# A change to a kernel

A Trainium2 kernel in raw Bass. Each change is traced through the code before it is run; then its result is given, and at the end why.

## The inputs

From the reference program:

~~~python
D_MODEL = 1024
BATCH = 1
SEQ = 128
DEPTH = 2
DEC_BATCH = 1
DEC_SEQ = 512
PAST_LEN = 128
GRID_W = 64
D_MIX = D_MODEL
D_ATTN = D_MIX // 2
D_CONV = D_MIX - D_ATTN
N_HEADS = 4
HEAD_DIM = D_ATTN // (2 * N_HEADS)
V_DIM = 2 * HEAD_DIM
CONV_W = 3
D_FF = 2816
ROPE_BASE = 10000.0
EPS = 1e-6
Q_BLOCK = 128
N_MOD = 6
D_IN = 3 * D_ATTN + 3 * D_CONV
SPLITS = (D_ATTN, 2 * D_ATTN, 3 * D_ATTN, 3 * D_ATTN + D_CONV, 3 * D_ATTN + 2 * D_CONV)
kernel_name = 'hybrid_diffattn_shortconv_dit_step'
_drawn_inputs = setup_inputs
def setup_inputs(seed: int = 0) -> dict:
    key = jax.random.key(seed)
    ks = jax.random.split(key, 24)
    f32 = jnp.float32
    nrm = lambda k, shape, s: jax.random.normal(k, shape, f32) * s
    return {
        'x_prompt': nrm(ks[0], (BATCH, SEQ, D_MODEL), 1.0),
        'x_sample': nrm(ks[1], (DEC_BATCH, DEC_SEQ, D_MODEL), 1.0),
        'cache_k': nrm(ks[2], (DEC_BATCH, DEPTH, PAST_LEN, N_HEADS, 2, HEAD_DIM), 1.0),
        'cache_v': nrm(ks[3], (DEC_BATCH, DEPTH, PAST_LEN, N_HEADS, V_DIM), 1.0),
        'c': nrm(ks[4], (DEC_BATCH, D_MODEL), 1.0),
        'c_ctx': nrm(ks[5], (D_MODEL,), 1.0),
        'w_mod': nrm(ks[6], (DEPTH, D_MODEL, N_MOD * D_MODEL), D_MODEL ** -0.5),
        'b_mod': nrm(ks[7], (DEPTH, N_MOD * D_MODEL), 0.02),
        'norm1_g': 1.0 + nrm(ks[8], (DEPTH, D_MODEL), 0.02),
        'w_in': nrm(ks[9], (DEPTH, D_MODEL, D_IN), D_MODEL ** -0.5),
        'q_norm_g': 1.0 + nrm(ks[10], (DEPTH, HEAD_DIM), 0.02),
        'k_norm_g': 1.0 + nrm(ks[11], (DEPTH, HEAD_DIM), 0.02),
        'lambda_q1': nrm(ks[12], (DEPTH, HEAD_DIM), 0.1),
        'lambda_k1': nrm(ks[13], (DEPTH, HEAD_DIM), 0.1),
        'lambda_q2': nrm(ks[14], (DEPTH, HEAD_DIM), 0.1),
        'lambda_k2': nrm(ks[15], (DEPTH, HEAD_DIM), 0.1),
        'subln_g': 1.0 + nrm(ks[16], (DEPTH, V_DIM), 0.02),
        'conv_w': nrm(ks[17], (DEPTH, CONV_W, D_CONV), CONV_W ** -0.5),
        'conv_norm_g': 1.0 + nrm(ks[18], (DEPTH, D_CONV), 0.02),
        'w_out': nrm(ks[19], (DEPTH, D_MIX, D_MODEL), D_MIX ** -0.5),
        'norm2_g': 1.0 + nrm(ks[20], (DEPTH, D_MODEL), 0.02),
        'w_up': nrm(ks[21], (DEPTH, D_MODEL, 2 * D_FF), D_MODEL ** -0.5),
        'ffn_conv_w': nrm(ks[22], (DEPTH, CONV_W, 2 * D_FF), CONV_W ** -0.5),
        'w_down': nrm(ks[23], (DEPTH, D_FF, D_MODEL), D_FF ** -0.5),
    }
def setup_inputs(seed=0):
    import zlib
    import numpy as np
    out = dict(_drawn_inputs(seed))
    spreads = {}
    factors = {'norm1_g': 2.932,
     'q_norm_g': 8.0,
     'lambda_q1': 3.171,
     'lambda_q2': 4.166,
     'lambda_k2': 5.615,
     'subln_g': 6.35,
     'conv_norm_g': 5.401,
     'norm2_g': 3.163}
    for name, (base, spread) in spreads.items():
        noise = np.random.default_rng([zlib.crc32(name.encode()), seed]).standard_normal(out[name].shape)
        drawn = base * np.exp(spread * noise) if base else spread * noise
        out[name] = __import__('jax').numpy.asarray(drawn.astype(out[name].dtype))
    for name, factor in factors.items():
        out[name] = (out[name] * factor).astype(out[name].dtype)
    return out
~~~

## The kernel

This version passes the check below. Parts that the changes do not touch are left out, as marked.

~~~python
import math
from contextlib import ExitStack
import concourse.bass as bass
import numpy as np
from concourse import mybir
F32 = mybir.dt.float32
F32R = mybir.dt.float32r
ALU = mybir.AluOpType
ACT = mybir.ActivationFunctionType
AX = mybir.AxisListType
ds = bass.ds
P = 128
D = 1024
KT = D // P
DEPTH = 2
SEQ, DEC, PAST = 128, 512, 128
NH, HD, VD = 4, 64, 128
D_ATTN = D_CONV = 512
FF = 2816
NMOD = 6
GRID_W = 64
EPS = 1e-6
SCALE = HD ** -0.5
T = 644
HALF = T // 2
C_PROMPT, C_SAMPLE = 1, 130
TOK_TILES = [C_PROMPT] + [C_SAMPLE + P * i for i in range(DEC // P)]
NT = len(TOK_TILES)
PIECES = [(C_PROMPT, SEQ, 0, C_PROMPT, 0), (C_SAMPLE, HALF - C_SAMPLE, 0, C_SAMPLE, 1),
          (HALF, C_SAMPLE + DEC - HALF, 1, 0, 1)]
TILE_CUTS = [(t, max(c0, h * HALF) - c0, min(c0 + P, (h + 1) * HALF) - max(c0, h * HALF), h, max(c0 - h * HALF, 0))
             for t, c0 in enumerate(TOK_TILES) for h in range(2) if max(c0, h * HALF) < min(c0 + P, (h + 1) * HALF)]
B_RMS = [(5, 6), (5, 6), (3, 4)]
B_SUM, C_SUM = 6, 400
N_KEY = PAST + DEC
TILE_SEQ = [0] + [1] * (DEC // P)
K_PROMPT, K_PAST, K_SAMPLE = 0, SEQ, SEQ + PAST
UC = 256
SLOT = KT * UC
QC, KH = 512, KT // 2
C_U, O_U, G_U = 6, 12, 16
N_SPLIT = 18
SPLIT_SLOT = N_SPLIT // 2
# ... lines 44 to 51 stand in the diff
BLK = KH * P
DW = 2 * P
MOD_PRE = 8
MOD_LAYER = 24
RAW_SLOT = N_SPLIT // 2
RAW_PRE = 0
MOD_PRE_G, MOD_LAYER_G = MOD_PRE // 2, MOD_LAYER // 2
NORM1, MIXN = 2 * KT, 2 * 4
NORMED = NORM1 + MIXN
LAG = 3
QUAD = 32
LAST = DEPTH - 1
POOL_FULL = 2
GAP_A = [10] * LAST + [6]
def load_order(l):
    order = []
    for n in range(2, N_SPLIT):
        if l == LAST and n == O_U + 2:
            order.append(("gap", 0))
        order.append(("split", n))
        if 3 <= n < 7:
            order.append(("pair", n - 1))
        elif l < LAST and n >= O_U + 2:
            order.append(("pair", n - O_U + 4))
    if l < LAST:
        order.append(("gap", 0))
    return order
ORDER = [load_order(l) for l in range(DEPTH)]
def pair_home(l, h):
    if h == GAP_A[l] + 1:
        return "x"
    return "t" if h >= 6 and h % 2 == 0 else "p"
def pair_landed(l, h):
    homes = [(i, j) for i in range(DEPTH) for j in range(2, GAP_A[i] + 2) if pair_home(i, j) == pair_home(l, h)]
    return 32 * (homes.index((l, h)) + 1)
B11, B12, B21, B22, T1, T2, T3 = range(7)
T4 = B12
BANKS = [(0, 1, 2), (3, 4, 5)]
B_GATE = [[(0, 1), (5, 6)], [(2, 3), (4, 7)]]
def chunk_of(g):
    return max(c for c in range(len(CHUNKS)) if CH0[c] <= g)
def s_gates(c):
    return [g for g in range(CH0[c], CH0[c] + CHUNKS[c]) if g not in CLASSIC]
def bank_set(g):
    step = sum(len(s_gates(c)) - 1 for c in range(chunk_of(g)))
    return (step + g - s_gates(chunk_of(g))[0]) % 2
def down_banks(c, m):
    last = bank_set(s_gates(c)[-1])
    other = BANKS[1 - last][0:2]
    return [other, (2, 5), BANKS[last][0:2]][m % 3]
def a22_block(g):
    return 7 - (g - s_gates(chunk_of(g))[0]) % 2
def s1_block(g):
    return (8, 1)[(g - s_gates(chunk_of(g))[0]) % 2]
S_GATES = [g for g in range(N_GATE) if g not in CLASSIC]
def su(l, g):
    return S_LAYER * l + S_GATES.index(g)
def loaded(l, g, b):
    if b >= 6 or b == 1:
        return 16 * (sum(b in (a22_block(j), s1_block(j)) for j in S_GATES) * l
                     + sum(b in (a22_block(j), s1_block(j)) for j in S_GATES if j <= g))
    return 16 * (su(l, g) + 1)
def summed(l, g):
    return 16 * (su(l, g) + 1)
def dm(l, c, m):
    return 8 * (len(CHUNKS) * l + c) + m
def dq(l, c, q):
    return 2 * (len(CHUNKS) * l + c) + q // 2
V_BMOD, V_N1, V_N2, V_CONV, V_CNG, V_SUB, V_FFN = 0, 48, 56, 64, 76, 80, 128
V_FT = 2 * FF // P
V_N = V_FFN + 3 * V_FT
ROUNDS = NH * NT
# ... lines 124 to 130 stand in the diff
MOD_BANK = 7
PRE_SLOT = {0: 0, 4: 2, 1: 1, 5: 3, 2: 4, 6: 5, 3: 6, 7: 7}
def mod_bank(l, h):
    return 2 if l is not None and h == GAP_A[l] + 1 else MOD_BANK
def sum_bank(l, h):
    return 4 if l and h == 1 else mod_bank(l, h)
LAM_INIT = [0.8 - 0.6 * math.exp(-0.3 * i) for i in range(DEPTH)]
def hybrid_step(nc, x_prompt, x_sample, cache_k, cache_v, c_sample, c_ctx, w_mod, b_mod, norm1_g, w_in, q_norm_g,
                k_norm_g, lambda_q1, lambda_k1, lambda_q2, lambda_k2, subln_g, conv_w, conv_norm_g, w_out,
                norm2_g, w_up, ffn_conv_w, w_down, ident_in, rope_in, y_prompt, y_sample, new_k, new_v):
    ctx = ExitStack()
    with ctx:
        def sb(name, shape, dt=F32, scope=None):
            return (scope or ctx).enter_context(nc.sbuf_tensor(name, shape, dt))
        def sem(name):
            return ctx.enter_context(nc.semaphore(name))
        x = sb("x", [P, KT, T])
        raw_all = sb("raw_all", [P, 9 * BLK])
        early = ExitStack()
        pre_w = sb("pre_w", [P, MOD_PRE // 2, SLOT], scope=early)
        early.close()
        w_hi = sb("w_hi", [P, 2, SLOT], F32R)
        w_lo = sb("w_lo", [P, 2, SLOT], F32R)
        rms5 = sb("rms5", [P, NT])
        rms5b = sb("rms5b", [P, NT])
        ssq = sb("ssq", [P, T])
        sq = sb("sq", [P, T])
        diag = sq
        tmp = sb("tmp", [P, 2, T])
        ident = sb("ident", [P, P])
        ones = sb("ones", [P, P])
        junk = sb("junk", [P, VD])
        rope = sb("rope", [P, 2, 4, HD])
        vecs = sb("vecs", [P, DEPTH, V_N])
        modv = sb("modv", [P, NMOD, KT, 2])
        gain = sb("gain", [P, KT, 2])
        cT = sb("cT", [P, KT, QUAD])
        mod_row = sb("mod_row", [P, 2 * UC])
        qkg = sb("qkg", [P, 2, DEPTH, HD])
        neglam = sb("neglam", [P, DEPTH])
        lam_s = sb("lam_s", [P, 4])
        eps = sb("eps", [P, 1])
        st8 = sb("st8", [P, 2, 8])
        mx = sb("mx", [P, 2, 2])
        nbias = sb("nbias", [P, 2, 2])
        sums = sb("sums", [P, 2, 2])
        rec = sb("rec", [P, 2, 2])
        ssq_o = sb("ssq_o", [P, ROUNDS])
        vrow = sb("vrow", [P, DEPTH, 3, P], scope=early)
        crow = sb("crow", [P, P], scope=early)
        brow = sb("brow", [1, 768], scope=early)
        lamb = sb("lamb", [P, 4, DEPTH, HD], scope=early)
        lamp = sb("lamp", [P, 2, DEPTH, HD], scope=early)
        xsq = sb("xsq", [P, NT, D], scope=early)
        early.close()
        mix = ExitStack()
        h_hi = sb("h_hi", [P, KT, T], F32R, scope=mix)
        h_lo = sb("h_lo", [P, KT, T], F32R, scope=mix)
        first = ExitStack()
        mod_q = sb("mod_q", [P, 4, SLOT], scope=first)
        first.close()
        aT = sb("aT", [P, N_KEY], scope=mix)
        rope_q = sb("rope_q", [P, 2, 2, 4, HD], scope=mix)
        qT = sb("qT", [P, NH, NT * P], scope=mix)
        kT = sb("kT", [P, NH, K_SAMPLE + DEC], scope=mix)
        v = sb("v", [P, 6, D_ATTN], scope=mix)
        pair = ExitStack()
        mod_p = sb("mod_p", [P, 2, SLOT], scope=pair)
        pair.close()
        cgb = sb("cgb", [P, 2, T], scope=mix)
        tap = tmp
        y = sb("y", [P, 4, T], scope=mix)
        sb("pair_rest", [P, 2 * SLOT - 6 * T], scope=mix)
        norm = ExitStack()
        hn = sb("hn", [P, 4, T], scope=norm)
        norm.close()
        prep = ExitStack()
        qraw = sb("qraw", [P, 2, D_ATTN], scope=prep)
        qn = sb("qn", [P, NT, D_ATTN], scope=prep)
        rt = sb("rt", [P, 2, D_ATTN], scope=prep)
        kc = sb("kc", [P, D_ATTN], scope=prep)
        prep.close()
        stage = ExitStack()
        xin = sb("xin", [P, NT, D], scope=stage)
        stage.close()
        att = ExitStack()
        probs = sb("probs", [P, 2, 2, N_KEY], scope=att)
        o = sb("o", [P, ROUNDS, VD], scope=att)
        att.close()
        mix.close()
        last_out = ExitStack()
        yo = sb("yo", [P, NT, D], scope=last_out)
        last_out.close()
        mlp = ExitStack()
        hc_hi = sb("hc_hi", [P, KH, 4, HALF], F32R, scope=mlp)
        hc_lo = sb("hc_lo", [P, KH, 4, HALF], F32R, scope=mlp)
        early_gap = ExitStack()
        mod_t = sb("mod_t", [P, 2, SLOT], scope=early_gap)
        early_gap.close()
        ht_hi = sb("ht_hi", [P, KH, 3, HALF], F32R, scope=mlp)
        ht_lo = sb("ht_lo", [P, KH, 3, HALF], F32R, scope=mlp)
        gap = ExitStack()
        mod_x = sb("mod_x", [P, 2, SLOT], scope=gap)
        gap.close()
        ub = sb("ub", [P, 2, T], scope=mlp)
        cen = tmp
        gt = sb("gt", [P, T], scope=mlp)
        s1 = sb("s1", [P, HALF], scope=mlp)
        u2 = sb("u2", [P, HALF], scope=mlp)
        p5 = sb("p5", [P, HALF], scope=mlp)
        ub_held = sb("ub_held", [P, 2, T], scope=mlp)
        plain = ExitStack()
# ... lines 243 to 249 stand in the diff
        probsT = ps[:, 5:7, :].rearrange("p b n -> p (b n)")
        tmp_h = tmp[:, :, :].rearrange("p a (b n) -> p (a b) n", n=HALF)
        xf = x[:, :, :].rearrange("p t n -> p (t n)")
        raw = raw_all[:, 0:2 * SLOT].rearrange("p (b n) -> p b n", b=2)
        raw_f = raw_all[:, :]
        raw_b = raw_all[:, :].rearrange("p (b n) -> p b n", n=BLK)
        whi_f, wlo_f = (t[:, :, :].rearrange("p b n -> p (b n)") for t in (w_hi, w_lo))
        whi_b, wlo_b = (t.rearrange("p (b n) -> p b n", n=BLK) for t in (whi_f, wlo_f))
        hb_hi, hb_lo = (t[:, :, :, :].rearrange("p k s n -> p k (s n)") for t in (hc_hi, hc_lo))
        hfv = hfull[:, :, :].rearrange("p k (h n) -> p k h n", h=2)
        mf = modv[:, :, :, :].rearrange("p v t s -> p (v t s)")
        raw_full = [sem("raw_full0"), sem("raw_full1")]
        pre_full = [sem("pre_full%d" % u) for u in range(MOD_PRE)]
        hi_done = [sem("hi_done0"), sem("hi_done1")]
        split_full = [sem("split_full0"), sem("split_full1")]
        unit_done = [sem("unit_done0"), sem("unit_done1")]
        mod_used = sem("mod_used")
        row_read, modT_full, mod_ready = sem("row_read"), sem("modT_full"), sem("mod_ready")
        c_in, small_in, rows_in, rope_full, xp_in, kv_in, out_done = (
            sem(s) for s in ("c_in", "small_in", "rows_in", "rope_full", "xp_in", "kv_in", "out_done"))
        part_in = [sem("part_in0"), sem("part_in1")]
        part_hi, part_lo = sem("part_hi"), sem("part_lo")
        id_in, rows_copied, halves_ready = sem("id_in"), sem("rows_copied"), sem("halves_ready")
        xs_in = [sem("xs_in0"), sem("xs_in1")]
        bank3_first = sem("bank3_first")
        sq_added, y_out = sem("sq_added"), sem("y_out")
        const_ready, silu_c, setup_full, setup_read = (sem("const_ready"), sem("silu_c"), sem("setup_full"),
                                                       sem("setup_read"))
        lam_ready, lam_exp, cT_ready = sem("lam_ready"), sem("lam_exp"), sem("cT_ready")
        xT_full, xT_read = sem("xT_full"), sem("xT_read")
        x_ready, sq_ready, ssq_ready = sem("x_ready"), sem("sq_ready"), sem("ssq_ready")
        stat_full, rms_ready = sem("stat_full"), sem("rms_ready")
        sum_ready = sem("sum_ready")
        diag_ready, rb_full = sem("diag_ready"), sem("rb_full")
        tmp_ready, hh_ready, h_ready = sem("tmp_ready"), sem("hh_ready"), sem("h_ready")
        qkv_full, qkv_read, qsq_ready, qsum_ready, qrms_ready, qk_ready, qkT_full, qkT_read, v_ready = (
            sem(s) for s in ("qkv_full", "qkv_read", "qsq_ready", "qsum_ready", "qrms_ready", "qk_ready",
                             "qkT_full", "qkT_read", "v_ready"))
        nk_out = sem("nk_out")
        conv_full, cg_read, xb_read = sem("conv_full"), sem("cg_read"), sem("xb_read")
        qk_full, max_ready, exp_done, a_ready, aT_full, aT_ready, pv_full, o_read = (
            sem(s) for s in ("qk_full", "max_ready", "exp_done", "a_ready", "aT_full", "aT_ready", "pv_full",
                             "o_read"))
        orms_ready, on_ready, oT_full, oT_hi, oT_read, mix_ready = (
            sem(s) for s in ("orms_ready", "on_ready", "oT_full", "oT_hi", "oT_read", "mix_ready"))
        out_full = sem("out_full")
        xr_ready, hh2_ready, h2_ready, tsum_ready, thi_ready, t_ready = (
            sem(s) for s in ("xr_ready", "hh2_ready", "h2_ready", "tsum_ready", "thi_ready", "t_ready"))
        modq_full, v_in = [sem("modq_full%d" % u) for u in range(4)], sem("v_in")
        modx_full, modt_full, modp_full = sem("modx_full"), sem("modt_full"), sem("modp_full")
        hf_ready, hp_ready, tap0_ready = sem("hf_ready"), sem("hp_ready"), sem("tap0_ready")
        blk_full = [sem("blk_full%d" % b) for b in range(9)]
        sum_full = {b: sem("sum_full%d" % b) for b in (1, 2, 4)}
        sum5_ready = sem("sum5_ready")
        up_hi = [sem("up_hi%d" % i) for i in range(4)]
        up_lo = [sem("up_lo%d" % i) for i in range(4)]
        dn_full, dn_hi, dn_lo = ([sem("%s%d" % (s, i)) for i in range(2)] for s in ("dn_full", "dn_hi", "dn_lo"))
        prod_done, gate_read = sem("prod_done"), sem("gate_read")
        s1_ready, p5_ready, u2_ready = sem("s1_ready"), sem("p5_ready"), sem("u2_ready")
        c11_ready, c12_ready, c21_ready, c22_ready = (sem(s) for s in ("c11_ready", "c12_ready", "c21_ready",
                                                                       "c22_ready"))
        cen_ready, taps_ready, silu_ready, gm_ready, gh_ready, g_ready = (
            sem(s) for s in ("cen_ready", "taps_ready", "silu_ready", "gm_ready", "gh_ready", "g_ready"))
        dn_done, dn_read = sem("dn_done"), sem("dn_read")
# ... lines 314 to 330 left out
        def _(sp):
# ... lines 332 to 367 left out
            for l in range(DEPTH):
# ... lines 369 to 388 left out
                    return (l, j + 8) if j < 16 else (l + 1, j - 16)
                def mod_pair(h):
                    if h == 6:
                        sp.wait_ge(o_read, ROUNDS * (l + 1))
                    elif h == 7:
                        sp.wait_ge(mix_ready, MIXN * (l + 1))
                    else:
                        free_of_mod(2 * h - (2 if h > 7 else 0))
                    buf, full = (mod_t, modt_full) if pair_home(l, h) == "t" else (mod_p, modp_full)
                    for i in range(2):
                        layer, unit = mod_source(2 * h + i)
                        sp.dma_start(buf[:, i, :].rearrange("p (t n) -> p t n", n=UC),
                                     w_mod_v[:, layer * KT:(layer + 1) * KT, unit * UC:(unit + 1) * UC]
                                     ).then_inc(full, 16)
                def gap_first():
                    sp.wait_ge(o_read, ROUNDS * (l + 1))
                    if l < LAST:
                        free_of_mod(2 * 9)
                    for i in range(2):
                        layer, unit = mod_source(2 * GAP_A[l] + i)
                        sp.dma_start(mod_t[:, i, :].rearrange("p (t n) -> p t n", n=UC),
                                     w_mod_v[:, layer * KT:(layer + 1) * KT, unit * UC:(unit + 1) * UC]
                                     ).then_inc(modt_full, 16)
                def gap_second():
                    sp.wait_ge(mix_ready, MIXN * (l + 1))
                    for i in range(2):
                        layer, unit = mod_source(2 * GAP_A[l] + 2 + i)
                        sp.dma_start(mod_x[:, i, :].rearrange("p (t n) -> p t n", n=UC),
                                     w_mod_v[:, layer * KT:(layer + 1) * KT, unit * UC:(unit + 1) * UC]
                                     ).then_inc(modx_full, 16)
                if l:
                    sp.wait_ge(dn_lo[1], dq(l - 1, len(CHUNKS) - 1, 3) + 1)
                    split_unit(1)
                for kind, n in ORDER[l]:
                    if l == 0 and (kind, n) == ("split", 3):
                        sp.wait_ge(mod_used, 6)
                        first_mods(0, (0, 1))
                    elif l == 0 and (kind, n) == ("pair", 2):
                        sp.wait_ge(mod_used, 8)
                        first_mods(0, (2, 3))
                    if kind == "gap":
                        gap_first()
                    elif kind == "pair":
                        mod_pair(n)
                    else:
                        free_of_split(n - 2)
                        if n < G_U:
                            split_unit(n)
                        else:
                            gate_unit(n % 2, CLASSIC[n - G_U])
                if l < LAST:
                    free_of_mod(2 * 10)
                gap_second()
                def free_of_slot0():
                    free_of_split(G_U)
                def block(b, row, half, g):
                    sp.dma_start(raw_f[:, BLK * b:BLK * (b + 1)].rearrange("p (t n) -> p t n", n=P),
                                 w_up_v[:, l * KT + KH * half:l * KT + KH * (half + 1),
                                        row * FF + g * P:row * FF + (g + 1) * P]).then_inc(blk_full[b], 16)
                def up_blocks(g):
                    n, c = su(l, g), chunk_of(g)
                    i = g - s_gates(c)[0]
                    if i >= 2:
                        sp.wait_ge(up_lo[3], n - 1)
                    elif c == 0:
# ... lines 454 to 459 stand in the diff
                        sp.wait_ge(sum_full[2], 16 * (n - 1))
                    elif i == 0 and n:
                        sp.wait_ge(up_lo[0], n)
                        sp.wait_ge(sum_full[2], 16 * n)
                    elif c == 0 and i:
                        free_of_slot0()
                    block(s1_block(g), 1, 0, g)
                    if i:
                        sp.wait_ge(up_lo[0], n)
                        sp.wait_ge(sum_full[4], 16 * n)
                    elif c == 0:
                        free_of_slot0()
                    else:
                        sp.wait_ge(dn_lo[0], dq(l, c - 1, 2) + 1)
                    block(0, 0, 0, g)
                    if i:
                        sp.wait_ge(up_lo[1], n)
                        sp.wait_ge(sum5_ready, n)
                    block(2, 0, 0, g)
                    block(3, 0, 1, g)
                    if i:
                        sp.wait_ge(up_lo[2], n)
                    elif c:
                        sp.wait_ge(dn_lo[1], dq(l, c - 1, 3) + 1)
                    block(4, 1, 0, g)
                    block(5, 0, 1, g)
                def down_block(c, q):
                    last = s_gates(c)[-1]
                    if q == 0:
                        sp.wait_ge(up_lo[1], su(l, last) + 1)
                        for b in (2, 4):
                            sp.wait_ge(sum_full[b], summed(l, last))
                        sp.wait_ge(sum5_ready, su(l, last) + 1)
                    elif q == 1:
                        sp.wait_ge(up_lo[3], su(l, last) + 1)
                    else:
                        sp.wait_ge(dn_lo[q % 2], dq(l, c, q - 2) + 1)
                    k0 = l * (FF // P) + CH0[c]
                    sp.dma_start(raw[:, q % 2, 0:CHUNKS[c] * DW].rearrange("p (t n) -> p t n", n=DW),
                                 w_down_v[:, k0:k0 + CHUNKS[c], q * DW:(q + 1) * DW]).then_inc(dn_full[q % 2], 16)
                for c in range(len(CHUNKS)):
                    for g in s_gates(c):
                        up_blocks(g)
                    for q in range(4):
                        down_block(c, q)
                if l < LAST:
                    sp.wait_ge(dn_lo[0], dq(l, len(CHUNKS) - 1, 2) + 1)
                    load(0, w_in_v, (l + 1) * KT, KH, 0, QC)
                    sp.wait_ge(prod_done, 7 * S_LAYER * (l + 1))
                    sp.wait_ge(taps_ready, 2 * N_GATE * (l + 1))
                    first_mods(l + 1, range(4))
            for j in range(2 * NT):
                kh, t = divmod(j, NT)
                sp.wait_ge(yT_read, j + 1)
                dst = y_prompt[0] if t == 0 else y_sample[0, (t - 1) * P:t * P, :]
                sp.dma_start(dst[:, kh * 512:(kh + 1) * 512], yo[:, t, kh * 512:(kh + 1) * 512]).then_inc(y_out, 16)
            sp.wait_ge(y_out, 16 * 2 * NT)
        @block.gpsimd
        def _(pool):
            ck = cache_k.rearrange("b l p h s d -> p (b l) (h s d)")
            cv = cache_v.rearrange("b l p h e -> p (b l) (h e)")
            nk = new_k.rearrange("b l p h s d -> p (b l) (h s d)")
            nv = new_v.rearrange("b l p h e -> p (b l) (h e)")
            pool.wait_ge(const_ready, 2)
# ... lines 524 to 587 left out
        def _(pe):
# ... lines 589 to 657 left out
            def turn_out(j):
# ... lines 659 to 663 left out
                for s in range(4):
                    ins = nc.tensor.transpose(ps[:, YT_BANKS[j], s * P:(s + 1) * P],
# ... lines 666 to 716 left out
            for l in range(DEPTH):
# ... lines 718 to 979 left out
                def product(b, part, bank, first):
# ... lines 981 to 990 left out
                    ins.then_inc(prod_done, 1)
# ... lines 992 to 1029 left out
                def down(c, m, k0, k1):
                    kf, b = CHUNKS[c], m // 2 % 2
                    wh, wl = (half[:, b, 0:kf * DW].rearrange("p (t n) -> p t n", n=DW)[
                        :, :, m % 2 * P:(m % 2 + 1) * P] for half in (w_hi, w_lo))
                    for h in range(2):
                        out = ps[:, down_banks(c, m)[h], 0:HALF]
                        for k in range(k0, k1):
                            gh, gl = (gg[:, k, i, h * HALF:(h + 1) * HALF] for i in range(2))
# ... lines 1038 to 1042 left out
                def down_chunk(c):
                    kf, n = CHUNKS[c], su(l, s_gates(c)[-1])
                    pe.wait_ge(dn_lo[0], dq(l, c, 0) + 1)
                    pe.wait_ge(g_ready, N_GATE * l + CH0[c] + kf - 1)
# ... lines 1047 to 1051 left out
                    pe.wait_ge(g_ready, N_GATE * l + CH0[c] + kf)
                    down(c, 0, kf - 1, kf)
                    down(c, 1, kf - 1, kf)
                    for m in range(2, KT):
                        if m % 2 == 0:
                            pe.wait_ge(dn_lo[m // 2 % 2], dq(l, c, m // 2) + 1)
# ... lines 1058 to 1060 left out
                        elif c < len(CHUNKS) - 1:
# ... lines 1062 to 1064 left out
                        if l == LAST and c == len(CHUNKS) - 1 and m == KT - 1:
# ... lines 1066 to 1068 left out
                for c in range(len(CHUNKS)):
# ... lines 1070 to 1075 left out
        def _(act):
# ... lines 1077 to 1119 left out
            def split_hi_of(l, n, i=None, size=SLOT):
# ... lines 1121 to 1123 left out
                if l and n < 2:
                    act.wait_ge(dn_done, dm(l - 1, len(CHUNKS) - 1, 5 + 2 * n) + 1)
# ... lines 1126 to 1138 left out
            for l in range(DEPTH):
# ... lines 1140 to 1279 left out
                def square(k, i=None):
                    act.wait_ge(x_ready, at(16 * l + (KT + k + 1), i, 2))
                    kx = at(k % KT * T, i, 2 * T)
                    A(sq[:, :], xf[:, ds(kx, T)] if i is not None else xf[:, kx:kx + T], ACT.Square
# ... lines 1284 to 1300 left out
                def h_high(k):
# ... lines 1302 to 1304 left out
                    base = k // KH * T
                    A(hb_hi[:, k % KH, base:base + T], hfull[:, k, :], ACT.Copy).then_inc(hh2_ready, 1)
# ... lines 1307 to 1315 left out
                def gate_copy(j):
                    act.wait_ge(unit_done[j], done(l, G_U + j))
                    u = (ub, ub_held)[j]
                    for s in range(2):
                        b0, b1 = B_GATE[j][s]
                        if b1 == b0 + 1:
                            ins = A(u[:, s, :].rearrange("p (h n) -> p h n", h=2), ps[:, b0:b1 + 1, 0:HALF],
                                    ACT.Copy)
                        else:
                            A(u[:, s, 0:HALF], ps[:, b0, 0:HALF], ACT.Copy)
                            ins = A(u[:, s, HALF:T], ps[:, b1, 0:HALF], ACT.Copy)
                    ins.then_inc(gate_read, 1)
                def c21(g):
                    n = su(l, g)
                    act.wait_ge(prod_done, 7 * n + 7)
                    act.wait_ge(taps_ready, 2 * (N_GATE * l + g))
                    A(ub[:, 1, 0:HALF], ps[:, BANKS[bank_set(g)][0], 0:HALF], ACT.Copy, scale=-1.0
                      ).then_inc(c21_ready, 1)
                def centre(g, s):
                    if g in CLASSIC:
                        act.wait_ge(gate_read, N_CLASSIC * l + CLASSIC.index(g) + 1)
                    else:
                        act.wait_ge(c12_ready, su(l, g) + 1)
                        if s:
                            act.wait_ge(c21_ready, su(l, g) + 1)
                    act.wait_ge(gm_ready, N_GATE * l + g)
                    w = V_FFN + V_FT + s * (V_FT // 2) + g
                    u = ub_held if g == HELD else ub
                    A(cen[:, s, :], u[:, s, :], ACT.Copy, scale=vecs[:, l, w:w + 1]).then_inc(cen_ready, 1)
                def silu(g):
                    act.wait_ge(taps_ready, 2 * (N_GATE * l + g) + 1)
                    A(cen[:, 0, :], cen[:, 0, :], ACT.Silu).then_inc(silu_ready, 1)
                def gate_hi(g):
                    c = chunk_of(g)
                    act.wait_ge(gm_ready, N_GATE * l + g + 1)
                    if dm(l, c, 0):
                        act.wait_ge(dn_done, dm(l, c, 0))
                    if g == FIRST + 1:
                        act.wait_ge(t_ready, 4 * l + 4)
                    A(gg[:, g - CH0[c], 0, :], gt[:, :], ACT.Copy).then_inc(gh_ready, 1)
                def up_split_hi(g, i):
                    n, c = su(l, g), chunk_of(g)
                    if g == FIRST:
                        act.wait_ge(unit_done[i // 2], done(l, G_U + i // 2))
                    elif g == s_gates(c)[0]:
                        act.wait_ge(dn_done, dm(l, c - 1, 5 + 2 * (i // 2)) + 1)
                    else:
                        act.wait_ge(prod_done, 7 * (n - 1) + (2, 4, 6, 7)[i])
                    if i == 3:
                        b = a22_block(g)
                        act.wait_ge(blk_full[b], loaded(l, g, b))
                        A(whi_f[:, 6 * BLK:7 * BLK], raw_f[:, b * BLK:(b + 1) * BLK], ACT.Copy).then_inc(up_hi[3], 1)
                        return
                    src = raw_b[:, 2 * i:2 * (i + 1), :]
                    if i == 0:
                        act.wait_ge(blk_full[0], loaded(l, g, 0))
                        act.wait_ge(sum_full[1], summed(l, g))
                        src = first_pair(g)
                    elif i == 1:
                        act.wait_ge(sum_full[2], summed(l, g))
                        act.wait_ge(blk_full[3], loaded(l, g, 3))
                    else:
                        act.wait_ge(sum_full[4], summed(l, g))
                        act.wait_ge(sum5_ready, su(l, g) + 1)
                    A(whi_b[:, 2 * i:2 * (i + 1), :], src, ACT.Copy).then_inc(up_hi[i], 1)
# ... lines 1381 to 1387 stand in the diff
                    w = CHUNKS[c] * DW
                    A(w_hi[:, q % 2, 0:w], raw[:, q % 2, 0:w], ACT.Copy).then_inc(dn_hi[q % 2], 1)
                def snapshot(g, dst, bank, product, read, ready):
                    n = su(l, g)
                    act.wait_ge(prod_done, 7 * n + product)
                    act.wait_ge(read, n)
                    A(dst[:, :], ps[:, bank, 0:HALF], ACT.Copy).then_inc(ready, 1)
                combo_hi(T1, 0, 0, 1)
                up_split_hi(FIRST, 0)
                gate_copy(0)
                combo_hi(T2, 1, 1, 3)
                up_split_hi(FIRST, 1)
                combo_hi(T3, 0, 1, 2)
                centre(0, 0)
                centre(0, 1)
                gate_copy(1)
                for c in range(len(CHUNKS)):
                    for g in s_gates(c):
                        bx, by, bz = BANKS[bank_set(g)]
                        prev = g - 1 if g > CH0[c] else None
                        nxt = g + 1 if g + 1 < CH0[c] + CHUNKS[c] else None
                        if g == s_gates(c)[0]:
                            up_split_hi(g, 2)
                        elif prev is not None:
                            c21(prev)
                            centre(prev, 1)
                        snapshot(g, s1, bx, 1, c11_ready, s1_ready)
                        if g == FIRST:
                            combo_hi(T4, 1, 0, 4)
                        up_split_hi(g, 3)
                        snapshot(g, p5, by, 2, c22_ready, p5_ready)
                        if g == FIRST:
                            snapshot(g, u2, bx, 3, c12_ready, u2_ready)
                        if prev is not None and prev != HELD:
                            silu(prev)
                        if nxt is not None:
                            up_split_hi(nxt, 0)
                        if g != FIRST:
                            snapshot(g, u2, bx, 3, c12_ready, u2_ready)
                        if prev is not None:
                            gate_hi(prev)
                        if nxt is not None:
                            up_split_hi(nxt, 1)
                            up_split_hi(nxt, 2)
                        else:
                            down_split_hi(c, 0)
                        centre(g, 0)
                    last = CH0[c] + CHUNKS[c] - 1
                    c21(last)
                    centre(last, 1)
                    down_split_hi(c, 1)
                    silu(last)
                    gate_hi(last)
                    if last + 1 == HELD:
                        centre(HELD, 0)
                        centre(HELD, 1)
                    down_split_hi(c, 2)
                    if last + 1 == HELD:
                        silu(HELD)
                    if c < len(CHUNKS) - 1:
                        down_split_hi(c, 3)
                        up_split_hi(s_gates(c + 1)[0], 0)
                        up_split_hi(s_gates(c + 1)[0], 1)
                    elif l < LAST:
# ... lines 1452 to 1462 left out
            for j in range(2 * NT):
                act.wait_ge(yT_full, j + 1)
                kh, t = divmod(j, NT)
                A(yo[:, t, kh * 512:(kh + 1) * 512], ps[:, YT_BANKS[j], :], ACT.Copy).then_inc(yT_read, 1)
        @block.vector
        def _(dve):
# ... lines 1469 to 1507 left out
            for a, e in ((0, 1), (C_SAMPLE - 1, C_SAMPLE), (T - 2, T)):
# ... lines 1509 to 1560 left out
            for l in range(DEPTH):
# ... lines 1562 to 1635 left out
                def clear_pads():
                    for buf in (h_hi, h_lo):
                        for a, e in ((0, 1), (C_SAMPLE - 1, C_SAMPLE), (T - 2, T)):
# ... lines 1639 to 1719 left out
                for i in range(HALVES):
# ... lines 1721 to 1765 left out
                    if kind == 1 and h:
# ... lines 1767 to 1771 left out
                        for j, off in ((0, 0), (2, 2)):
                            dve.drain()
                            V.scalar_tensor_tensor(out=tap[:, tile, 1:T - 1], in0=z[:, off:off + T - 2],
                                                   scalar=cw(j), in1=tap[:, tile, 1:T - 1], op0=ALU.mult, op1=ALU.add)
# ... lines 1776 to 1818 left out
                def add_to_x(banks, vec, k, i, signal):
                    for c0, n, h, p0, s in PIECES:
                        g0 = (vec * KT + k) * 2 + s
                        gate = mf[:, g0:g0 + 1] if i is None else mf[:, ds(i * 4 + g0, 1)]
                        a = k * T + c0
                        xs = xf[:, a:a + n] if i is None else xf[:, ds(i * (2 * T) + a, n)]
# ... lines 1825 to 1857 left out
                for i in range(KT + 2):
# ... lines 1859 to 1866 left out
                    if i >= 2:
                        k = i - 2
                        base = k // KH * T
                        dve.wait_ge(hh2_ready, KT * l + k + 1)
                        V.tensor_tensor(hb_lo[:, k % KH, base:base + T], hfull[:, k, :],
                                        hb_hi[:, k % KH, base:base + T].bitcast(F32), ALU.subtract
# ... lines 1873 to 1879 left out
                def taps(g, s, j):
                    w = V_FFN + j * V_FT + s * (V_FT // 2) + g
                    u = ub_held if g == HELD else ub
                    return V.scalar_tensor_tensor(out=cen[:, s, 1:T - 1], in0=u[:, s, j:j + T - 2],
                                                  scalar=vecs[:, l, w:w + 1], in1=cen[:, s, 1:T - 1], op0=ALU.mult,
# ... lines 1885 to 1898 left out
                def gate_lo(g):
                    c = chunk_of(g)
                    dve.wait_ge(gh_ready, N_GATE * l + g + 1)
                    V.tensor_tensor(gg[:, g - CH0[c], 1, :], gt[:, :], gg[:, g - CH0[c], 0, :].bitcast(F32),
# ... lines 1903 to 1913 left out
                def down_split_lo(c, q):
                    dve.wait_ge(dn_hi[q % 2], dq(l, c, q) + 1)
                    w = CHUNKS[c] * DW
                    V.tensor_tensor(w_lo[:, q % 2, 0:w], raw[:, q % 2, 0:w], w_hi[:, q % 2, 0:w].bitcast(F32),
                                    ALU.subtract).then_inc(dn_lo[q % 2], 1)
                def c11(g):
                    n = su(l, g)
                    dve.wait_ge(prod_done, 7 * n + 4)
# ... lines 1922 to 1924 left out
                def c22(g):
                    n = su(l, g)
                    dve.wait_ge(prod_done, 7 * n + 5)
                    dve.wait_ge(p5_ready, n + 1)
                    V.scalar_tensor_tensor(out=ub[:, 1, HALF:T], in0=ps[:, BANKS[bank_set(g)][0], 0:HALF],
                                           scalar=-1.0, in1=p5[:, :], op0=ALU.mult, op1=ALU.subtract
                                           ).then_inc(c22_ready, 1)
                def c12(g):
                    n = su(l, g)
                    dve.wait_ge(prod_done, 7 * n + 6)
                    dve.wait_ge(u2_ready, n + 1)
                    V.tensor_tensor(ub[:, 0, HALF:T], ps[:, BANKS[bank_set(g)][1], 0:HALF], u2[:, :], ALU.add
                                    ).then_inc(c12_ready, 1)
                def down_add(c, m):
                    dve.wait_ge(dn_done, dm(l, c, m) + 1)
                    add_to_x(down_banks(c, m), 5, m, None, x_ready if c == len(CHUNKS) - 1 else dn_read)
# ... lines 1941 to 1955 left out
                for c in range(len(CHUNKS)):
                    for g in s_gates(c):
                        prev = g - 1 if g > CH0[c] else None
                        nxt = g + 1 if g + 1 < CH0[c] + CHUNKS[c] else None
# ... lines 1960 to 1982 left out
                            c22(g)
                        if nxt is not None:
                            up_split_lo(nxt, 1)
                            c12(g)
                            up_split_lo(nxt, 2)
                        else:
                            down_split_lo(c, 0)
                            c12(g)
                    last = CH0[c] + CHUNKS[c] - 1
                    first_taps(last)
                    last_taps(last)
                    gate_mult(last)
                    gate_lo(last)
                    down_split_lo(c, 1)
                    final = c == len(CHUNKS) - 1
                    if final and l < LAST:
                        V.memset(ssq[:, :], 0.0)
                    def square_sum(m):
                        if final and l < LAST:
                            add_square(KT + m, None, m == KT - 2)
                    down_add(c, 0)
                    if last + 1 == HELD:
                        first_taps(HELD)
                        last_taps(HELD)
                    down_split_lo(c, 2)
                    square_sum(0)
                    down_add(c, 1)
                    square_sum(1)
                    down_add(c, 2)
                    if last + 1 == HELD:
                        gate_mult(HELD)
                    down_split_lo(c, 3)
                    square_sum(2)
                    down_add(c, 3)
                    square_sum(3)
                    down_add(c, 4)
                    square_sum(4)
                    if not final:
                        up_split_lo(s_gates(c + 1)[0], 0)
                    down_add(c, 5)
                    if final and l < LAST:
                        split_lo_of(l + 1, 0)
                    square_sum(5)
                    if not final:
                        up_split_lo(s_gates(c + 1)[0], 1)
                        continue
                    down_add(c, 6)
                    square_sum(6)
                    down_add(c, 7)
def _tables():
    half = HD // 2
    nf = HD // 4
    inv = (10000.0 ** (-np.arange(nf, dtype=np.float32) / nf)).astype(np.float32)
    tok = np.arange(DEC)
    ang = np.concatenate([np.tile(pos.astype(np.float32)[:, None] * inv[None], (1, 2))
                          for pos in (tok // GRID_W, tok % GRID_W)], axis=1)
    sign = np.tile(np.repeat(np.float32([-1, 1]), nf), 2)
    both = np.stack([np.cos(ang), np.sin(ang) * sign]).astype(np.float32)
    assert both.shape == (2, DEC, 2 * half)
    return {"ident": np.eye(P, dtype=np.float32),
            "rope": np.ascontiguousarray(both.reshape(2, DEC // P, P, HD).transpose(2, 0, 1, 3))}
_INS = ['x_prompt', 'x_sample', 'cache_k', 'cache_v', 'c', 'c_ctx', 'w_mod', 'b_mod', 'norm1_g', 'w_in', 'q_norm_g',
        'k_norm_g', 'lambda_q1', 'lambda_k1', 'lambda_q2', 'lambda_k2', 'subln_g', 'conv_w', 'conv_norm_g', 'w_out',
        'norm2_g', 'w_up', 'ffn_conv_w', 'w_down']
_OUTS = [(1, SEQ, D), (1, DEC, D), (1, DEPTH, SEQ, NH, 2, HD), (1, DEPTH, SEQ, NH, VD)]
# ... lines 2048 to 2054 stand in the diff
        a = np.ascontiguousarray(inputs[name] if name in inputs else tables[name])
        arrays[f"in_{name}_dram"] = a
        args.append(nc.dram_tensor(f"in_{name}_dram", a.shape, mybir.dt.from_np(a.dtype), kind="ExternalInput").ap())
    for i, shape in enumerate(_OUTS):
        args.append(nc.dram_tensor(f"out_{i}_dram", shape, F32, kind="ExternalOutput").ap())
    hybrid_step(nc, *args)
    r = _run(nc, [arrays], core_ids=[0])
    return tuple(r.results[0][f"out_{i}_dram"] for i in range(len(_OUTS)))
~~~

## The check

Each version is built for the chip and then run in the instruction-level simulator with its race detector on. The run must end, and the outputs must be finite and agree with the reference within bounds. A version can fail by a data race, a semaphore race, a deadlock, NaN or inf, wrong values, a read of memory that it has not written, or a refusal by the build. The simulator fills memory that was never written with NaN and refuses most reads of bytes that still belong to an earlier tile.

## Change 1, to the kernel above

~~~diff
--- before.py
+++ after.py
@@ -44,8 +44,8 @@
 N_GATE = FF // P
 CLASSIC = [0, 6]
 N_CLASSIC = len(CLASSIC)
-CHUNKS = [6, 6, 5, 5]
-CH0 = [0, 6, 12, 17]
+CHUNKS = [6, 8, 8]
+CH0 = [0, 6, 14]
 S_LAYER = N_GATE - N_CLASSIC
 FIRST = 1
 HELD = CLASSIC[1]
@@ -124,7 +124,7 @@
 HALVES = 24
 N_SMALL = 8
 N_ROWS = 10
-YT_BANKS = [6, 7, 0, 1, 3, 4, 2, 5, 6, 7]
+YT_BANKS = [6, 7, 3, 4, 0, 1, 2, 5, 6, 7]
 YT_EARLY = 3
 YT_WAITS = {0: 4, 2: 6, 4: 7, NT: KT}
 OT_BANKS = [2, 3, 4, 0, 1]
@@ -243,7 +243,7 @@
         g_early = sb("g_early", [P, 2, 2, T], scope=plain)
         hfull = sb("hfull", [P, KT, T], scope=plain)
         plain.close()
-        gg = sb("gg", [P, CHUNKS[0], 2, T], F32R, scope=mlp)
+        gg = sb("gg", [P, max(CHUNKS), 2, T], F32R, scope=mlp)
         mlp.close()
         ps = ctx.enter_context(nc.psum_tensor("ps", [P, 8, 512], F32))
         scores = ps[:, 2:5, :].rearrange("p b n -> p (b n)")
@@ -454,6 +454,7 @@
                         free_of_split(G_U + 1)
                     elif i == 0:
                         sp.wait_ge(up_lo[3], n)
+                        sp.wait_ge(dn_lo[1], dq(l, c - 1, 3) + 1)
                     block(a22_block(g), 1, 1, g)
                     if i >= 2:
                         sp.wait_ge(up_lo[0], n - 1)
@@ -1381,7 +1382,7 @@
                 def down_split_hi(c, q):
                     n = su(l, s_gates(c)[-1])
                     if q < 2:
-                        act.wait_ge(prod_done, 7 * n + (3, 7)[q])
+                        act.wait_ge(prod_done, 7 * n + (4, 7)[q])
                     else:
                         act.wait_ge(dn_done, dm(l, c, 2 * q - 3) + 1)
                     act.wait_ge(dn_full[q % 2], 16 * (dq(l, c, q) + 1))
@@ -2048,7 +2049,8 @@
 def kernel(**inputs):
     import concourse.bacc as _bacc
     from concourse.bass_utils import run_bass_kernel_spmd as _run
-    nc = _bacc.Bacc("TRN2", target_bir_lowering=False, num_devices=1)
+    nc = _bacc.Bacc("TRN2", target_bir_lowering=False, num_devices=1,
+                     dynamic_dma_scratch_size=2048)
     tables = _tables()
     arrays, args = {}, []
     for name in _INS + ["ident", "rope"]:
~~~

### Trace

1. The hunks, in order.
 - `CHUNKS`/`CH0`: four down-projection chunks become three, `[6, 8, 8]` starting at 0, 6, 14. Every `dm`, `dq`, `bank_set`, `a22_block`, `s1_block`, `loaded` index follows.
 - `YT_BANKS`: output transposes 2..5 swap banks (0,1) and (3,4).
 - `gg`: 8 gate slots instead of 6.
 - SP: an added wait on `dn_lo[1]` before a chunk's first `a22_block` load.
 - ACT `down_split_hi`: the threshold for q=0 goes from product 3 to product 4.
 - Bacc: `dynamic_dma_scratch_size=2048`.

2. Index arithmetic. N_GATE = 2816/128 = 22, and 6+8+8 = 22. `CLASSIC=[0, 6]`, so the s-gates are 1..5, 7..13 and 14..21: 5+7+8 = 20 = S_LAYER. HELD = 6 is still `CH0[1]`, so `last + 1 == HELD` holds at chunk 0 only. `dq` spans 2 per chunk and parity: for chunks 0, 1, 2 of layer 0, q=3 gives dq+1 = 2, 4, 6; layer 1 starts at 6. Each chunk makes two `dn_lo[1]` increments, so the counts agree. `dm` starts layer 1 at 24, with 8 `dn_done` per chunk.

3. Space, in fp32 per partition. Base: x 5152, raw_all 4608, w_hi and w_lo 8192, ssq/sq/tmp 2576, rms 10, ident/ones/junk 384, rope 512, vecs 520, modv 96, gain 16, cT 256, mod_row 512, qkg 256, small ones 7+32+20. Total 23149. mlp: hc 10304, ht 7728, ub..ub_held 4186, gg 8*2*644 = 10304, total 32522. The sum is 55671, or 222684 bytes. The Trainium skill gives 224 KiB active, 229376 bytes; less 2048 leaves 227328, a margin of about 4,500 bytes. That margin exceeds 32-byte rounding of some fifty tensors. The old sum was 212380 against about 212,800. It fits.

4. Does the longer `gg` cover bytes of another scope? The mix scope is 10304+640+1024+2560+3072+3072+1288+2576+232+5120 = 29888, ending at 53037. The added `gg` slots 6 and 7 start at 53095. `hfull` still lies under slots 2..5, guarded by the `t_ready` wait in `gate_hi` at `FIRST + 1`. Slots 6 and 7 are written by `gate_hi` and `gate_lo` before `g_ready` admits `down`. The suspicion closes.

5. Down loads in raw. `CHUNKS[c]*DW` = 8*256 = 2048 = SLOT, so q even now covers blocks 0..3 and q odd blocks 4..7; with 6 they were 0..2 and 4..6. Blocks 3 and 7 are newly overwritten. Block 3 is read by split pair 1, whose low half signals `up_lo[1]`; q=0 waits `up_lo[1]` for the last gate, `sum_full[2]`, `sum_full[4]` and `sum5_ready`. Block 7 holds a22 of gate 13 (i=6), and `up_lo[3]` is waited at q=1 after those same sum waits on the same queue. In chunk 2 the last gate has i=7, so its a22 sits in block 6 and its s1 in block 1. Block 1 is freed by pair 0's low half and by `sum_full[2]`; q=0 waits `sum_full[2]` and pair 1's low half, which comes later in the printed order of DVE low splits as far as those lines show. The exact sum sources are in left-out lines.

6. Reload after a down pass. Chunk 2, gate 14: i=0, a22 into block 7. Before the load SP meets the added `sp.wait_ge(dn_lo[1], dq(l, 1, 3) + 1)`, value 4 at l=0, so q=3 of chunk 1 has been read from blocks 4..7. s1 goes to block 8, outside `raw`. Block 0 waits `dn_lo[0]` for q=2, which also covers 2 and 3, and block 1 at i=1. Block 6 at i=1 follows the same passed waits in SP order. `loaded` counts per-block uses from the same functions; parities at chunk joins (7 then 7, 8 then 8) are guarded by `up_lo[3]` ≥ n and by `up_lo[0]` ≥ n. At the layer join 6/1 is followed by 7/8, no clash.

7. Can the added SP wait hang? q=3's low split needs ACT `down_split_hi(c, 3)`, gated by `dn_done` of m=3. ACT issues it before `up_split_hi(s_gates(c + 1)[0], 0)`, and DVE issues `down_split_lo(c, 3)` before `up_split_lo(..., 0)`. Nothing on that path needs gate 14's a22. No cycle.

8. w_hi reuse. q=0 now overwrites blocks 0..3. `up_split_hi` frees pair 1 at product 4 through `(2, 4, 6, 7)[i]`; the new threshold 4 is that value. q=1 takes blocks 4..7 after product 7. Does waiting for product 4 hang ACT? At the same place a non-last gate runs `up_split_hi(nxt, 1)`, waiting for product 4 after the same snapshots (products 1, 2, 3). No further ACT instruction is due for product 4, so the wait is met. w_lo follows `dn_hi`.

9. Banks. `bank_set`: chunk 0 runs 0,1,0,1,0; chunk 1 has step 4, gate 13 gives 0; chunk 2 has step 10, gate 14 gives 0 and gate 21 gives 1. Thus in chunk 2 `down_banks` is (0,1), (2,5), (3,4). Gate 20 used set (0,1,2) and gate 21 (3,4,5), so m=0 takes the other set, and m=1 takes one third bank from each set, as before by symmetry. The PE waits there are in left-out lines.

10. Output transposes. In chunk 2: m=5 in (3,4), m=6 in (0,1), m=7 in (2,5). `YT_WAITS` demands 6 `x_ready` at j=2, whose bank is now 3; 7 at j=4, bank 0; KT at j=5 before banks 1, 2, 5. With the old list j=2 would write bank 0 before m=6 was read; the swapped list matches. The early three are 6, 7, 3, none of them m=7's (2,5).

11. Layer 0 into layer 1. `sum_bank` puts the sum of h=1 in bank 4, now freed at m=5 rather than m=6, so earlier. Banks 0 and 1 are freed at m=6, later than before; the first layer-1 users are left out. `B_RMS` needs all of x, so its products come after the last `down_add`. No printed line shows an early user of 0 or 1.

12. Scratch. Pool DMAs use the ring; the Trainium skill warns of hangs when a DMA's descriptors exceed the SBUF carveout. Pool's DMA lines are left out. No fault follows from the printed lines.

13. Forecast. No certain fault was found. The riskiest new access is the load of a22 into block 7, which the previous q=3 now occupies; the added `dn_lo[1]` wait closes it. Residual risk is in unseen PE bank waits and the smaller scratch. The version is expected to pass.

Verdict before the run: it passes the check (chance of passing: 83 in 100).

### Result

The version passed the check. It also gave the right result on a Trainium2 chip.

## Why change 1 passed

A near version failed with a data race:

~~~text
RaceCondition: Single-core race (core 0)
WRITE(raw_all) without proper synchronization with prior op WRITE(raw_all) that updates dn_full1 to 64, but this WRITE only waited on dn_full1 >= 48. Both are SDMA packets (numbered per (queue, engine) ring, over the whole run, in the order their producers registered them): prior is packets on HWDGE queue of SP (qSPDynamicHW) engines 0,1,2,3,4,5,6,7,8,9,10,11,12,13,14,15 (#171 on engine 0); current is packets on HWDGE queue of SP (qSPDynamicHW) engines 0,1,2,3,4,5,6,7,8,9,10,11,12,13,14,15 (#172 on engine 0): same ring (engine 0), but no packet from #171 up to (not including) #172 carries DMB  [cut]
[cut]
~~~

From that version to this one:

~~~diff
--- before.py
+++ after.py
@@ -125,5 +125,5 @@
 N_SMALL = 8
 N_ROWS = 10
-YT_BANKS = [6, 7, 0, 1, 3, 4, 2, 5, 6, 7]
+YT_BANKS = [6, 7, 3, 4, 0, 1, 2, 5, 6, 7]
 YT_EARLY = 3
 YT_WAITS = {0: 4, 2: 6, 4: 7, NT: KT}
@@ -455,4 +455,5 @@
                     elif i == 0:
                         sp.wait_ge(up_lo[3], n)
+                        sp.wait_ge(dn_lo[1], dq(l, c - 1, 3) + 1)
                     block(a22_block(g), 1, 1, g)
                     if i >= 2:
~~~

The weak place is the first `up_blocks` load after a down pass. An 8-gate chunk makes `CHUNKS[c] * DW` = 8*256 = 2048 = SLOT, so the q=3 load into `raw[:, 1]` fills blocks 4..7. With 6 gates it stopped at block 6, so block 7 needed no guard against a down load in the old kernel. Gate 14 has i=0 in its chunk, so `a22_block` gives 7. `sp.wait_ge(up_lo[3], n)` shows only that gate 13's a22 was read.

The near version lacked `sp.wait_ge(dn_lo[1], dq(l, c - 1, 3) + 1)` ahead of this load. It also kept the old `YT_BANKS`, which names PSUM banks and has no part in a race on `raw_all`. Its message names a `raw_all` write that takes `dn_full1` to 64: the fourth load on that semaphore, chunk 1's q=3 in layer 0. The next packet on the ring is, in SP's printed order, gate 14's `block(a22_block(g), 1, 1, g)`, and it was covered only up to 48. Chunk 0 still has 6 gates, so the first join is clean.

With the wait, `dn_lo[1]` must reach 4. That follows ACT's wait for `dn_full[1]` at 64 and both split reads. The same value is also waited before block 4, so the new line moves that wait ahead of block 7. The rule is in the message, and the Trainium skill's DMA page agrees: sharing a ring does not order two DMAs that write the same bytes, so the second has to wait until the first has completed.

The trace in hindsight. The forecast was right. Step 6 decided it: it put gate 14's a22 in block 7, found q=3 of chunk 1 there, and closed it with the added wait at value 4. The near run confirms that pair's first half exactly, at `dn_full1` 64. Step 7 rightly found no cycle.



Steps 5, 9, 11 and 12 rested partly on left-out lines: the sources of the sums, the PE bank waits, the first layer-1 users of banks 0 and 1, and the Pool DMAs. The pass settles those doubts for the checker. Separately, the chip run gave the right result. Step 3's 222684 bytes exceeds the old limit of about 212,800, so the smaller scratch was needed; the build's acceptance confirms it fits.

To carry over. When a chunk count grows a load into a shared staging buffer, recompute which blocks it now covers, and check that the next load into each newly covered block waits for the reader of the earlier load, not just for that block's former user.
